# A change to a kernel

A Trainium2 kernel in raw Bass. Each change is traced through the code before it is run; then its result is given, and at the end why.

## The inputs

From the reference program:

~~~python
D_MODEL = 1024
BATCH = 1
SEQ = 256
DEPTH = 1
CTX_LEN = 256
GRID_W = 64
HEAD_DIM = 64
GQA_HEADS = 8
GQA_KV_HEADS = 2
GQA_GROUP = GQA_HEADS // GQA_KV_HEADS
DIFF_HEADS = 4
DIFF_V_DIM = 2 * HEAD_DIM
MIX_WIDTH = GQA_HEADS * HEAD_DIM + DIFF_HEADS * DIFF_V_DIM
A_Q_COLS = GQA_HEADS * HEAD_DIM
A_KV_COLS = GQA_KV_HEADS * HEAD_DIM
B_QK_COLS = DIFF_HEADS * 2 * HEAD_DIM
B_V_COLS = DIFF_HEADS * DIFF_V_DIM
QKV_COLS = A_Q_COLS + 2 * A_KV_COLS + 2 * B_QK_COLS + B_V_COLS
Q_BLOCK = 128
ROPE_THETA = 10000.0
N_EXPERTS = 32
TOP_K = 4
D_FF = D_MODEL
SWIGLU_ALPHA = 1.702
SWIGLU_LIMIT = 7.0
EXPERT_BLOCK = 128
N_MOD = 6
EPS = 1e-6
DEPTH_2 = 2
N_MIXERS = 2
N_RET = (DEPTH_2 + 1) // 2
N_S5 = DEPTH_2 // 2
RET_HEADS = 4
RET_DK = D_MODEL // RET_HEADS
RET_DV = 2 * RET_DK
RET_QK = RET_HEADS * RET_DK
RET_V = RET_HEADS * RET_DV
RET_PROJ = 2 * RET_QK + 2 * RET_V
RET_CHUNK = 128
ROPE_BASE = 10000.0
S5_GROUP = 16
S5_GROUPS = D_MODEL // S5_GROUP
S5_STATE = 64
def setup_inputs(seed=0):
    out = dict(first_inputs(seed))
    for name, value in second_inputs(seed + 1).items():
        if name != "x":
            out[name + "_2"] = value
    return out
def setup_inputs(seed=0):
    import zlib
    import numpy as np
    out = dict(_drawn_inputs(seed))
    spreads = {}
    factors = {'g_attn': 3.538,
     'gqa_q_norm': 8.0,
     'gqa_k_norm': 8.0,
     'b_router': 3.978,
     'b_in': 8.0,
     'b_out': 8.0,
     's5_lam_re_2': 64.0,
     's5_log_dt_2': 16.211,
     's5_b_re_2': 25.743,
     's5_b_im_2': 24.979,
     's5_c_re_2': 23.706,
     's5_c_im_2': 28.024,
     'ffn_conv_b_2': 5.172,
     'final_norm_g_2': 7.944,
     'diff_subln': 3.825,
     's5_lam_im_2': 5.839}
    for name, (base, spread) in spreads.items():
        noise = np.random.default_rng([zlib.crc32(name.encode()), seed]).standard_normal(out[name].shape)
        drawn = base * np.exp(spread * noise) if base else spread * noise
        out[name] = __import__('jax').numpy.asarray(drawn.astype(out[name].dtype))
    for name, factor in factors.items():
        out[name] = (out[name] * factor).astype(out[name].dtype)
    return out
~~~

## The kernel

This version passes the check below. Parts that the changes do not touch are left out, as marked.

~~~python
from contextlib import ExitStack
import numpy as np
import concourse.bass as bass
from concourse import mybir
F32 = mybir.dt.float32
I32 = mybir.dt.int32
U32 = mybir.dt.uint32
ALU = mybir.AluOpType
ACT = mybir.ActivationFunctionType
AX_X = mybir.AxisListType.X
P = 128
T = 256
TT = T // P
D = 1024
KD = D // P
# ... lines 16 to 43 left out
FF = 2816
KF = FF // P
# ... lines 46 to 60 left out
RING = 6
SLAB = 4096
BANK = 512
ARENA = 17040
# ... lines 65 to 77 left out
CONST = {}
# ... lines 79 to 89 left out
def constants():
    c = np.zeros((P, N_CONST), np.float32)
    def put(name, a):
        at, width = CONST[name]
# ... lines 94 to 99 left out
    for d in range(P):
        first = d % 32 < 16
        perm[d + 16 if first else d - 16, d] = -1.0 if first else 1.0
# ... lines 103 to 110 left out
    put("before", p[:, None] < p[None, :])
# ... lines 112 to 131 left out
MOD_KEYS = ([("ada", s) for s in range(12)] + [("ada2", 0, s) for s in range(12)]
            + [("ada2", 1, s) for s in (0, 1, 2, 3, 4, 5, 10, 11, 6, 7, 8, 9)])
MOD_NUMBER = {key: n for n, key in enumerate(MOD_KEYS)}
GROUP_END = [4, 8, 12, 16, 19, 24, 26, 32, 36]
ROWS_BANK = [4, None, 7, 0, 1, 7, 5, 4, 6]
GAP_KEYS = MOD_KEYS[19:24]
# ... lines 138 to 143 stand in the diff
SEVEN_FIRST = (1, 5, 6, 7, 2, 4, 3)
# ... lines 145 to 153 stand in the diff
    return group, n - (GROUP_END[group - 1] if group else 0)
def attention_slabs():
    keys = iter(MOD_KEYS[12:19])
    steps = [[next(keys) for _ in range(n)] for n in STEP_SLABS]
# ... lines 158 to 164 left out
def retention_steps():
# ... lines 166 to 172 left out
    return steps + [("cols", 7), ("rout", 0), ("rvar", RET_HEADS - 1), ("rout", 1)]
RET_STEPS = retention_steps()
def plan():
# ... lines 176 to 179 left out
        turn.update(among=banks, next=0)
# ... lines 181 to 199 left out
        for key in keys:
            slabs[key] = turn["chunks"]
    chunk(("norm", 1))
    for key in MOD_KEYS[:4]:
# ... lines 204 to 208 left out
    for key in SUMMED[:2]:
        slab(key, 0)
    slab("qb", 2)
    for key in SUMMED[2:4]:
        slab(key, 0)
    slab("kb", 4)
    for key in SUMMED[4:SUMMED_1]:
# ... lines 216 to 222 left out
    for t in range(STEPS):
        for group in ended:
            chunk(("cols", group))
        for key in ATT_SLABS[t]:
# ... lines 227 to 234 left out
    for key in GAP_KEYS[:2]:
# ... lines 236 to 238 left out
    for key in GAP_KEYS[2:]:
# ... lines 240 to 242 left out
    chunk(("pos", 0), ("gates", 0), ("cols", 5))
# ... lines 244 to 246 left out
    for key in MOD_KEYS[24:26]:
        slab(key, 0)
    slab(("rq", 0), 2)
    chunk(("cols", 6))
# ... lines 251 to 255 left out
        for key in SUMMED[SUMMED_1 + 2 * s:SUMMED_1 + 2 * s + 2]:
# ... lines 257 to 264 left out
    def ffn(layer):
        if layer == 0:
            slab(MOD_KEYS[32], 0)
        chunk(("norm", 5 + 2 * layer))
        if layer == 0:
# ... lines 270 to 276 stand in the diff
            if layer == 0 and s == 0:
                chunk(("cols", 8))
        for s in range(0, 8, 2):
            if layer in SEVEN_DOWN:
# ... lines 281 to 301 left out
CHUNK, BANK_OF, USE, SLABS, ROPE_USES, SLABS_1, UNITS = plan()
SLAB_KEYS = list(SLABS)
UNIT_KEYS = list(UNITS)
# ... lines 305 to 310 left out
def places():
# ... lines 312 to 317 left out
    for _, j in HELD_SLABS:
# ... lines 319 to 321 left out
    for key in SLAB_KEYS[SLABS_1:]:
# ... lines 323 to 327 left out
        at, freed[key] = queue.pop(0)
# ... lines 329 to 332 left out
SLOT, FULL, FREED, HELD = places()
# ... lines 334 to 342 left out
def transformer_blocks_kernel(nc, small, const, xT, cT, pos, w_ada, w_qkv, w_o, w_router, w_in,
# ... lines 344 to 346 left out
    with ctx:
# ... lines 348 to 351 left out
        ring = sb("ring", [P, RING, SLAB])
# ... lines 353 to 358 left out
        mod2 = sb("mod2", [P, 2, 48])
        aff = sb("aff", [P, 8, KD])
# ... lines 361 to 364 left out
        arena = sb("arena", [P, ARENA])
# ... lines 366 to 447 left out
        at = KD * T + TT * D + KD * T + KD * P
# ... lines 449 to 468 left out
        spare = consts[:, CONST["rope_perm"][0]:CONST["rope_perm"][0] + 1024]
        mod_sums += [a.rearrange("p (s n) -> p s n", n=BANK) for a in (flat(sq[:, 0:4, :]), spare, flat(ro))]
        after_decay = con("decay")
        cut = Carve(after_h2)
        val = cut(KF, T)
        after_val = cut.at
        conv = after_decay[:, 0:4 * T].rearrange("p (a b) -> p a b", b=2 * T)
        conv_t = after_decay[:, 4 * T:8 * T].rearrange("p (a b) -> p a b", b=2 * T)
        cut = Carve(after_val)
# ... lines 478 to 482 left out
        b_powers = [a.rearrange("p (c u n) -> p c u n", c=2, n=P) for a in (flat(s5_k), ring[:, HELD[2], :])]
# ... lines 484 to 492 left out
        assert cut.at <= after_val
# ... lines 494 to 496 left out
        held = [ring[:, at, :] for at in HELD]
        assert HELD[1] == HELD[0] + 1 and HELD[3] == HELD[2] + 1
        s5_g = flat(ring[:, HELD[0]:HELD[0] + 2, :]).rearrange("p (u c n) -> p u c n", u=S5_PAIRS, c=2)
        s5_c_pow = flat(ring[:, HELD[2]:HELD[2] + 2, :]).rearrange("p (u c n) -> p u c n", u=S5_PAIRS, c=2)
        at = CONST["rope_perm"][0]
        assert CONST["fold"][0] - at >= 1024
        spare = consts[:, at:at + 1024]
        c_t = [spare[:, 512 * n:512 * n + 512].rearrange("p (a b) -> p a b", b=GROUP) for n in range(2)]
        b_block = after_decay.rearrange("p (c u n) -> p c u n", c=2, n=32)
        tab_t, tab_u = spare[:, 0:BANK], spare[:, BANK:2 * BANK]
        in_frame = spare.rearrange("p (c u t) -> p c u t", c=2, t=S5_CHUNKS)
# ... lines 508 to 510 left out
        d_eye = spare.rearrange("p (u n) -> p u n", n=32)
        sum_room = flat(ring[:, HELD[2]:HELD[2] + 2, :])
        conv_sums = psum[:, 4:6, :]
# ... lines 514 to 529 stand in the diff
            w = [slab(("down", layer, s + n)) for n in range(2)]
            n = KF // 2 * P
            s3, s2, s4 = (down_sums[s // 2 % 2][:, n * i:n * i + n].rearrange("p (k m) -> p k m", m=P)
                          for i in ((0, 1, 1) if s else (0, 1, 2)))
            return {"A11": w[0][:, 0:KF:2, :], "A12": w[0][:, 1:KF:2, :], "A21": w[1][:, 0:KF:2, :],
                    "A22": w[1][:, 1:KF:2, :], "S1": w[1][:, 0:KF:2, :], "S2": s2, "S3": s3, "S4": s4}
# ... lines 536 to 538 left out
        def down_blocks():
            b = {f"B{j + 1}{l + 1}": val[:, j:KF:2, P * l:P * l + P] for j in range(2) for l in range(2)}
            return b | {f"T{n + 1}": down_tokens[:, n] for n in range(4)}
        def up_out(s, i, l):
            m = 4 * s + 2 * i
            out = val[:, m:m + 2, :] if m < KF else gates_at[s % 2][:, 2 * i:2 * i + 2, :]
            return out[:, :, P * l:P * l + P]
# ... lines 546 to 575 left out
        ring_full = [sem(f"ring_full{i}") for i in range(RING)]
        stored = sem("stored")
        acc_ready = sem("acc_ready")
# ... lines 579 to 581 left out
        rows_used = sem("modulation_rows_used")
# ... lines 583 to 585 left out
        affine_ready = sem("affine_ready")
# ... lines 587 to 640 left out
        weights_summed = sem("weights_summed")
# ... lines 642 to 653 left out
        s5_g_copied = sem("s5_g_copied")
# ... lines 655 to 696 left out
        def cols(w, n0, n1):
            return w[:, n0:n1].rearrange("(k p) n -> p k n", p=P)
        def source(key):
# ... lines 700 to 702 left out
            if kind == "ada":
                return cols(w_ada, BANK * s, BANK * s + BANK)
            if kind == "ada2":
                return cols(w_ada2[key[1]], BANK * s, BANK * s + BANK)
            if kind in QKV_COLS:
                return cols(w_qkv, *QKV_COLS[kind])
            if kind in ("wo0", "wo1"):
                n = int(kind[2])
                return cols(w_o, BANK * n, BANK * n + BANK)
            if kind in ("rq", "rk", "rv", "rg"):
                n = {"rq": 0, "rk": 2, "rv": 4, "rg": 8}[kind] + s
                return cols(w_ret, BANK * n, BANK * n + BANK)
            if kind == "rout":
                return w_rout[s]
            if kind == "up":
                return cols(w_up[key[1]], BANK * s, BANK * s + BANK)
            if kind == "down":
                return w_down[key[1], s]
            if kind == "s5in":
                return cols(w_s5in, BANK * s, BANK * s + BANK)
            assert kind == "glu"
            return cols(w_glu, BANK * s, BANK * s + BANK)
        QKV_COLS = {"qa": (0, 512), "kva": (512, 768), "qb": (768, 1280), "kb": (1280, 1792),
                    "vb": (1792, 2304)}
        def in_ring(slot, src):
            a, b = src.shape[1], src.shape[2]
            return ring[:, slot, 0:a * b].rearrange("p (a b) -> p a b", b=b)
        def in_rows(slot, k_tiles):
            return ring[:, slot, :].rearrange("p (a b) -> p a b", a=k_tiles)
        def slab(key):
            return in_ring(SLOT[key], source(key))
# ... lines 734 to 743 left out
        def read_done(ins, key):
            ins.then_inc(acc_free[BANK_OF[key]], 1)
        def copied(eng, key):
            eng.wait_ge(acc_free[BANK_OF[key]], USE[key] + 1)
        def product(key, p, m_tiles):
# ... lines 749 to 755 stand in the diff
        EARLY_KEYS = [("rout", s) for s in range(EARLY_ROUT)]
        def slab_left(eng, key):
            if key in SUMMED:
                eng.wait_ge(mod_summed, SUMMED.index(key) + 1)
            elif key in MOD_NUMBER:
                eng.wait_ge(rows_used, MOD_NUMBER[key] + 1)
# ... lines 762 to 778 left out
        NORMS = {
# ... lines 780 to 782 left out
            3: (x, h2, 3, mod2[:, 0, 0:8]),
            5: (x, h2, 4, mod2[:, 0, 24:32]),
            6: (x, h2, 5, mod2[:, 1, 0:8]),
            7: (x, h2, 6, mod2[:, 1, 24:32]),
# ... lines 787 to 811 left out
        def _(sp):
# ... lines 813 to 816 left out
            def load_slot(at, src):
                out = ring[:, at, :] if len(src.shape) == 2 else in_ring(at, src)
                sp.dma_start(out, src).then_inc(ring_full[at], 16)
# ... lines 820 to 896 left out
            with sp.If(n_jobs > 0):
                with sp.Fori(0, n_jobs) as i:
                    job = sp.value_load(jobs[0:1, bass.ds(i, 1)], min_val=0, max_val=(BLOCKS - 1) * E)
                    for j in range(6):
# ... lines 901 to 903 left out
                        sp.dma_start(ring[:, slot_at(MOE_0 + j), :], src).then_inc(again_full[j], 16)
# ... lines 905 to 921 left out
        def _(pe):
# ... lines 923 to 931 left out
            def arrived(key):
                pe.wait_ge(ring_full[SLOT[key]], FULL[key])
# ... lines 934 to 952 left out
            def seven_products(key, a, b, blocks_ready=None):
                unit, order = UNITS[key]
                n_k, m_tiles = a["A11"].shape[1], a["A11"].shape[2] // P
                def starts(p):
                    begin((key, p))
                    if PRODUCTS[p][0] in SUM_NUMBER:
                        pe.wait_ge(weights_summed, 4 * unit + SUM_NUMBER[PRODUCTS[p][0]])
# ... lines 960 to 971 left out
            def products_together(key, a, b, ks, pair_ready):
                unit, order = UNITS[key]
                for k in ks:
                    pair_ready(k)
                    for p in order:
                        of_a, of_b = PRODUCTS[p]
                        if k == ks[0]:
                            if p not in SHARES:
                                begin((key, p))
                            if of_a in SUM_NUMBER:
                                pe.wait_ge(weights_summed, 4 * unit + SUM_NUMBER[of_a])
# ... lines 983 to 1005 left out
            def h_tiles(i):
                return lambda k: pe.wait_ge(h_ready, H_BASE[i] + k + 1)
            def modulation_rows(key):
# ... lines 1009 to 1013 left out
                if group == 0:
# ... lines 1015 to 1019 left out
                    ins.then_inc(rows_used, 1)
# ... lines 1021 to 1026 left out
                ins.then_inc(rows_used, 1)
            def summed_rows(group, n0, n1):
                pe.wait_ge(mod_summed, n1)
                for n in range(n1 - n0):
                    q = n % 4
                    nc.tensor.matmul(psum[32 * q:32 * q + 32, ROWS_BANK[group], :], unit[:, 7 - n:39 - n],
                                     summed_in(n0 + n), start=(n < 4), stop=(n + 4 >= n1 - n0)
                                     ).then_inc(rows_used, 1)
# ... lines 1035 to 1241 left out
            nc.tensor.matmul(b[:, 0:E], con("before"), mask[:, 0, :], start=True, stop=True)
            nc.tensor.matmul(b[:, E:2 * E], con("ones"), mask[:, 0, :], start=True, stop=False)
            nc.tensor.matmul(b[:, E:2 * E], con("before"), mask[:, 1, :], start=False, stop=True)
# ... lines 1245 to 1275 left out
            def experts(s, halves, i, full, tile, first=False, wide=False, last_pair=False):
# ... lines 1277 to 1307 left out
                def up(j):
# ... lines 1309 to 1356 left out
            def first_full(j):
                if j == 2:
                    pe.wait_ge(early_in, 16)
                else:
                    n = SLABS_1 + j if j < 2 else MOE_0 + j
                    pe.wait_ge(ring_full[slot_at(n)], 16 * (n // RING + 1))
# ... lines 1363 to 1369 left out
            def pair_full(i):
                def full(j):
# ... lines 1372 to 1374 left out
                    else:
                        held = [h for h in HELD_SLABS if h < (i, j)]
                        pe.wait_ge(ring_full[slot_at(MOE_0 + j)], 32 * i + 16 * loads_of(j, held))
# ... lines 1378 to 1386 left out
            def loop_full(i):
                return lambda j: pe.wait_ge(ring_full[slot_at(MOE_0 + j)], i * 32 + 16 * loads_of(j, HELD_SLABS))
# ... lines 1389 to 1478 left out
            def turn_g(part):
                pe.wait_ge(s5_b_powers, part // 2 + 1)
                pe.wait_ge(s5_g_copied, part)
                for u in range(PART):
                    for c in range(2):
                        at = (2 * u + c) * P
                        ins = nc.tensor.transpose(flat(psum[:, 4:8, :])[:, at:at + P],
                                                  b_powers[part // 2][:, c, PART * (part % 2) + u, :], con("ident"))
                ins.then_inc(s5_g_turned, 1)
# ... lines 1488 to 1497 left out
            def first_blocks(layer):
                def ready(name, k):
                    if name[0] == "T":
                        n = {"T1": 1, "T3": 2, "T2": 3, "T4": 4}[name]
                        pe.wait_ge(tokens_summed, summed_tokens("up", layer, n))
                    else:
                        pe.wait_ge(h_ready, H_BASE[5 + 2 * layer] + 4 * int(name[1]) - 3 + k)
                return ready
            def last_pairs(layer):
                def ready(k):
                    pe.wait_ge(tokens_summed, summed_tokens("down", layer, (GATE_PAIRS[layer].index(k) + 1) // 2 + 1))
                return ready
            def ffn(layer):
                if layer == 0:
                    pe.wait_ge(rout_added, 1)
                    modulation_rows(MOD_KEYS[32])
# ... lines 1514 to 1519 left out
                if layer == 0:
                    turn_b()
# ... lines 1522 to 1538 stand in the diff
                            arrived(("down", layer, s + n))
                        if s:
                            seven_products(("down", layer, s), down_weights(layer, s), down_blocks())
                        else:
                            products_together(("down", layer, s), down_weights(layer, s), down_blocks(),
                                              GATE_PAIRS[layer], last_pairs(layer))
                    return
                for s in range(8):
                    features(("down", layer, s), lambda k: val[:, k, :], 1, k_tiles=KF, m_tiles=1,
                             first=(lambda k: pe.wait_ge(act_ready, 11 * layer + k // 2 + 1)) if s == 0 else None)
# ... lines 1549 to 1640 left out
        def _(act):
# ... lines 1642 to 1689 left out
            def scale_and_shift(i):
                _, out, row, shift = NORMS[i]
                act.wait_ge(affine_ready, AFFINE[i])
# ... lines 1693 to 1697 left out
            def copy_rows(group):
# ... lines 1699 to 1704 left out
                act.wait_ge(rows_used, GROUP_END[group])
                nc.scalar.activation(rows_of(group), psum[:, ROWS_BANK[group], :], ACT.Copy).then_inc(rows_copied, 1)
# ... lines 1707 to 1754 left out
            def copy_turned(t, a):
# ... lines 1756 to 1764 left out
                nc.scalar.activation(turned_at(t, a)[:, :, b * P:b * P + P], src, ACT.Copy).then_inc(pt_ready, 1)
# ... lines 1766 to 1809 left out
            def copy_bank(s, out, src, signal):
                nc.scalar.activation(out, src, ACT.Copy).then_inc(signal, 1)
# ... lines 1812 to 1858 left out
            for s in range(4):
                for t in range(TT):
# ... lines 1861 to 1863 left out
                    read_done(nc.scalar.activation(v_of_head, bank(key), ACT.Copy, accum_out=v_mean[:, n:n + 1]), key)
                    copied(act, key)
                    own.link(nc.scalar.activation(v_mean[:, 8 + n:9 + n], v_mean[:, n:n + 1], ACT.Copy,
# ... lines 1867 to 1891 left out
            for step in RET_STEPS:
# ... lines 1893 to 1900 left out
                    nc.scalar.activation(flat(sq[:, 2 * c:2 * c + 2, :]), bank(step), ACT.Square).then_inc(ret_sq, 1)
                elif kind == "rvar":
                    guess(step, rstd[:, 3 * (h % 2), :], T, 512, ret_guess)
            def copy_g(part):
                act.wait_ge(s5_g_turned, part + 1)
                for n in range(4):
                    at = PART * part + 2 * n
                    ins = nc.scalar.activation(s5_g[:, at:at + 2].rearrange("p u c n -> p (u c n)"),
                                               psum[:, 4 + n, :], ACT.Copy)
                ins.then_inc(s5_g_copied, 1)
            def copy_k():
                act.wait_ge(s5_zeroed, 1)
                act.wait_ge(s5_k_summed, 1)
                for q in range(4):
                    src = flat(psum[32 * q:32 * q + 32, 4:6, :]).rearrange("p (j n) -> p j n", n=P)
                    for lag in range(LAG):
                        ins = nc.scalar.activation(s5_k[32 * lag:32 * lag + 32, q:S5_PAIRS:4, 32 * lag:P],
                                                   src[:, :, 0:P - 32 * lag], ACT.Copy)
                ins.then_inc(s5_k_copied, 1)
            def copy_first(key, m_tiles):
                unit, _ = UNITS[key]
# ... lines 1922 to 1928 stand in the diff
                    read_done(ins, (key, 1))
            def conv_begin(layer, n):
                m = GATE_PAIRS[layer][n]
# ... lines 1932 to 1934 left out
                for p in (5, 4) if i else (2, 3):
                    copied(act, (("up", layer, s), p))
# ... lines 1937 to 1946 left out
            def copy_pairs(layer, group):
# ... lines 1948 to 1951 left out
                nc.scalar.activation(pair_copy[:, 0:2 * len(at), :], val[:, 2 * at.start:2 * at.stop, :], ACT.Copy
                                     ).then_inc(pair_copied, 1)
            def seven_up(layer):
                done = 0
                for s in range(11):
# ... lines 1957 to 1962 left out
                    copy_first(("up", layer, s), 2)
# ... lines 1964 to 1971 left out
                pair_tanh(layer, 10)
                copy_pairs(layer, 5)
# ... lines 1974 to 1980 stand in the diff
                    return
                if layer == 0:
                    act.wait_ge(s5_b_turned, 1)
                    for c in range(2):
                        ins = nc.scalar.activation(flat(b_turned[:, c]), psum[:, 4 + c, :], ACT.Copy)
                    ins.then_inc(s5_b_copied, 1)
                    copy_rows(8)
# ... lines 1988 to 1994 stand in the diff
                            copy(key, val[:, 2 * n:2 * n + 2, :])
                            continue
# ... lines 1997 to 2000 left out
                        for a in range(2):
                            k = 2 * m + a
                            ins = nc.scalar.activation(conv[:, m % 2, a * T:a * T + T], half(key, a), ACT.Identity,
                                                       scale=w[:, 2, k:k + 1], bias=b[:, k:k + 1])
# ... lines 2005 to 2012 stand in the diff
                        for lag in range(LAG):
                            out = d_lag[32 * lag:32 * lag + 32, :].rearrange("p (j q) -> p j q", q=4)[:, :, q]
                            ins = nc.scalar.activation(out, sml("s5_d")[32 * q:32 * q + 32, :], ACT.Copy)
# ... lines 2016 to 2024 left out
            for part in range(S5_PARTS):
# ... lines 2026 to 2028 left out
                for q in range(4 if part else 2):
                    for lag in range(LAG):
                        ins = nc.scalar.activation(u_lag[32 * lag:32 * lag + 32, lagged(part, q), :],
                                                   src[32 * q:32 * q + 32, :, :, lag], ACT.Copy)
                read_done(ins, key)
# ... lines 2034 to 2040 left out
            def even_lags(part):
                act.wait_ge(s5_gelu, part + 1)
                for lag in (0, 2):
                    for q in range(4):
                        ins = nc.scalar.activation(
                            y5[32 * q:32 * q + 32, 2 * part:2 * part + 2, :].rearrange("p m (t a) -> p m t a", a=LAG)
                            [:, :, :, lag], y_lag[32 * lag:32 * lag + 32, lagged(part, q), :], ACT.Copy)
# ... lines 2048 to 2074 left out
        def _(dve):
# ... lines 2076 to 2086 left out
                def add(a, b):
                    return V.tensor_tensor(a, a, b, ALU.add)
# ... lines 2089 to 2097 left out
            def norm(i):
                src, out, row, _ = NORMS[i]
# ... lines 2100 to 2117 left out
            def sum_modulation(n0, n1):
                for n in range(n0, n1):
                    key, out = SUMMED[n], summed_in(n)
                    dve.wait_ge(ring_full[SLOT[key]], FULL[key])
# ... lines 2122 to 2130 left out
            def modulation(group):
                key = ("cols", group)
                read_ready(dve, key)
                at = 16 * (group % 3)
                if group == 2:
                    src = bank(key)[:, 0:32].rearrange("p (m n) -> p n m", n=8)
                    out = mod[:, 16:48, 0].rearrange("p (n m) -> p n m", m=4)
                    b = sml("b_ada")[:, 16:48].rearrange("p (n m) -> p n m", m=4)
                    ins = V.tensor_tensor(out, src, b, ALU.add)
                elif group == 0:
                    src = bank(key)[:, 0:32].rearrange("p (m s c) -> p s m c", s=4, c=2)
                    out = mod[:, at:at + 16, :].rearrange("p (s m) c -> p s m c", m=4)
                    b = sml("b_ada")[:, at:at + 16].rearrange("p (s m) -> p s m", m=4)
                    ins = V.tensor_tensor(out, src, b.unsqueeze(3).to_broadcast([P, 4, 4, 2]), ALU.add)
                else:
                    layer, pieces = {3: (0, [(0, 4, 0)]), 4: (0, [(0, 3, 16)]), 5: (0, [(0, 5, 28)]),
                                     6: (1, [(0, 2, 0)]), 7: (1, [(0, 4, 8), (4, 6, 40)]), 8: (1, [(0, 4, 24)])}[group]
                    for n0, n1, at in pieces:
                        src = bank(key)[:, 0:32].rearrange("p (m n) -> p n m", n=8)[:, n0:n1, :]
                        width = 4 * (n1 - n0)
                        out = mod2[:, layer, at:at + width].rearrange("p (s m) -> p s m", m=4)
                        b = sml("b_ada2")[:, 48 * layer + at:48 * layer + at + width].rearrange("p (s m) -> p s m", m=4)
                        ins = V.tensor_tensor(out, src, b, ALU.add)
                        if n1 != pieces[-1][1]:
                            own.mark(ins)
                read_done(ins, key)
# ... lines 2157 to 2163 left out
            V.scalar_tensor_tensor(out=aff[:, 1, :], in0=mod[:, 8:16, 0], scalar=1.0, in1=sml("g_attn"),
                                   op0=ALU.add, op1=ALU.mult).then_inc(affine_ready, 1)
# ... lines 2166 to 2238 left out
            V.scalar_tensor_tensor(out=aff[:, 2, :], in0=mod[:, 32:40, 0], scalar=1.0, in1=sml("g_ffn"),
                                   op0=ALU.add, op1=ALU.mult).then_inc(affine_ready, 1)
# ... lines 2241 to 2285 left out
            V.tensor_tensor(top_e[:, :, 0:TOP_K], top[:, :, 0:TOP_K],
                            top[:, :, 0:1].to_broadcast([P, TT, TOP_K]), ALU.subtract).then_inc(top_ready, 1)
# ... lines 2288 to 2446 left out
            V.tensor_scalar(aff[:, 4, :], mod2[:, 0, 32:40], 1.0, None, ALU.add).then_inc(affine_ready, 1)
# ... lines 2448 to 2597 left out
            for step in RET_STEPS:
                kind, h = step[0], step[1]
                key = step
                if kind == "cols":
# ... lines 2602 to 2604 left out
                    V.tensor_scalar(aff[:, 5, :], mod2[:, 1, 8:16], 1.0, None, ALU.add).then_inc(affine_ready, 1)
# ... lines 2606 to 2617 left out
                elif kind == "ro":
# ... lines 2619 to 2623 left out
                    read_done(V.scalar_tensor_tensor(out=g, in0=bank(key), scalar=0.5, in1=g, op0=ALU.mult,
                                                     op1=ALU.mult), key)
                elif kind == "rvar":
                    read_ready(dve, key)
                    y = rstd[:, 3 * (h % 2), :]
                    read_done(refine(half(key, 0), y, rstd[:, 1, :], rstd[:, 2, :], 512, ret_guess, h + 1), key)
# ... lines 2630 to 2635 left out
            for s in range(EARLY_ROUT):
                dve.wait_ge(rout_ready, s + 1)
                for m in range(2):
                    k = 2 * s + m
                    ins = V.scalar_tensor_tensor(out=x[:, k, :], in0=psum[:, 6 + s, T * m:T * m + T],
                                                 scalar=mod2[:, 0, 16 + k:17 + k], in1=x[:, k, :],
# ... lines 2642 to 2646 left out
            for s, key in enumerate(keys):
                if s == 1:
                    add_squares(5)
                add_to_x(key, 2 * (EARLY_ROUT + s), mod2[:, 0, 16:24])
# ... lines 2651 to 2653 left out
            def first_sums(layer):
                b = up_blocks()
                def sub(out, a, c):
                    return V.tensor_tensor(b[out], b[a], b[c], ALU.subtract)
                at = summed_tokens("up", layer, 0)
                dve.wait_ge(h_ready, H_BASE[5 + 2 * layer] + 4)
                sub("T1", "B12", "B11").then_inc(tokens_summed, 1)
                dve.wait_ge(h_ready, H_BASE[5 + 2 * layer] + 8)
                sub("T3", "B22", "B12").then_inc(tokens_summed, 1)
                dve.wait_ge(tokens_summed, at + 1)
# ... lines 2664 to 2669 stand in the diff
                if len(out.shape) == 3:
                    a, src = two(a), two(src)
                else:
# ... lines 2673 to 2687 stand in the diff
                own.link(plus_product(key, 5, 1, with_sixth, with_fifth))
                own.link(plus_product(key, 5, 1, with_seventh, product(key, 5, 1)))
            def lagged_sums(layer, n):
                m = GATE_PAIRS[layer][n]
# ... lines 2692 to 2703 left out
            def finish_pair(layer, n):
                m = GATE_PAIRS[layer][n]
# ... lines 2706 to 2708 left out
                for p in (2, 3, 4, 5):
                    copied(dve, (("up", layer, m // 2), p))
# ... lines 2711 to 2714 left out
            def pair_sums(layer, group):
# ... lines 2716 to 2719 left out
                def sub(out, a, c):
                    return V.tensor_tensor(b[out], b[a], b[c], ALU.subtract)
                dve.wait_ge(pair_copied, 6 * SEVEN_DOWN.index(layer) + group + 1)
                own.link(sub("T1", "copy12", "B11"))
                own.mark(sub("T3", "B22", "copy12"))
# ... lines 2725 to 2730 stand in the diff
                    key = ("up", layer, s)
                    late = range(done, done + pairs_of(s - 1))
# ... lines 2733 to 2735 left out
                    with_sixth_product(key, 2)
# ... lines 2737 to 2739 left out
                    read_done(with_seventh_and_fifth(key, 2, up_out(s, 1, 1)), (key, 5))
                    for n in late[1:]:
                        lagged_sums(layer, n)
                    read_done(plus_product(key, 2, 2, first_product, up_out(s, 0, 0)), (key, 2))
                    read_done(plus_product(key, 4, 2, with_seventh, up_out(s, 1, 0)), (key, 4))
                    if s == 10:
                        read_done(plus_product(key, 3, 2, with_fifth, up_out(s, 0, 1)), (key, 3))
# ... lines 2747 to 2749 left out
                    if s < 10:
                        read_done(plus_product(key, 3, 2, with_fifth, up_out(s, 0, 1)), (key, 3))
                for n in range(done, 11):
                    lagged_sums(layer, n)
                    finish_pair(layer, n - 1)
                pair_sums(layer, 4)
# ... lines 2756 to 2761 stand in the diff
                        add_squares(6 + 2 * layer)
                    gate = mod2[:, layer, 40 + s:42 + s]
                    def add(p, i, l):
                        at = x[:, s + i, P * l:P * l + P]
                        read_done(V.scalar_tensor_tensor(out=at, in0=product(key, p, 1), scalar=gate[:, i:i + 1],
                                                         in1=at, op0=ALU.mult, op1=ALU.add), (key, p))
                    if s == 0:
                        sums_together(key)
                    else:
                        with_sixth_product(key, 1)
                        own.link(with_seventh_and_fifth(key, 1, product(key, 5, 1)))
                    add(5, 1, 1)
                    for p, a, i, l in ((2, first_product, 0, 0), (4, with_seventh, 1, 0), (3, with_fifth, 0, 1)):
                        own.link(plus_product(key, p, 1, a, product(key, p, 1)))
                        add(p, i, l)
                    for p in (5, 2, 4, 3):
                        copied(dve, (key, p))
                    V.memset(tiny[:, 499:500], 0.0).then_inc(down_added, 1)
# ... lines 2780 to 2793 stand in the diff
                    key = (("up", layer, n // 2), n % 2)
                    dve.wait_ge(conv_start, 22 * layer + 2 * m + 2)
                    ps = two(bank(key))
                    cv = two(conv[:, m % 2, :])
                    for lag in (1, 2):
                        for a in range(2):
# ... lines 2800 to 2803 left out
                            if lag == 2 and a == 1:
                                read_done(ins, key)
# ... lines 2806 to 2816 left out
            def add_down(layer):
                keys = [(("down", layer, s), 0) for s in range(8)]
                for s, key in enumerate(keys):
                    if s == 6:
                        add_squares(6 + 2 * layer)
                    add_to_x(key, s, mod2[:, layer, 40:48], n=1)
                x_complete(keys)
            def finish(layer, m):
                dve.wait_ge(conv_tanh, 11 * layer + m + 1)
# ... lines 2826 to 2832 stand in the diff
                dve.wait_ge(act_ready, 11 * layer + m + 1)
            ffn(0)
# ... lines 2835 to 2850 left out
            def to_frame(part):
# ... lines 2852 to 2859 left out
                own.link(V.tensor_tensor(in_frame[:, 1], in_frame[:, 1], scanned[:, 0], ALU.subtract))
# ... lines 2861 to 2864 left out
            def from_frame(part):
# ... lines 2866 to 2870 left out
                own.mark(V.tensor_tensor(out[:, 0], out[:, 0], in_frame[:, 1], ALU.subtract))
# ... lines 2872 to 2920 left out
        def _(pool):
# ... lines 2922 to 2984 left out
            for n in range(2):
                if n == 1:
                    pool.wait_ge(rows_used, len(MOD_KEYS))
# ... lines 2988 to 3070 left out
            def weight_sums(key, a, free=None):
                def add(out, x0, x1, op):
                    return G.tensor_tensor(a[out], a[x0], a[x1], op)
                n = 4 * UNITS[key][0]
                add("S3", "A11", "A21", ALU.subtract).then_inc(weights_summed, 1)
                pool.wait_ge(weights_summed, n + 1)
                add("S1", "A21", "A22", ALU.add).then_inc(weights_summed, 1)
                pool.wait_ge(weights_summed, n + 2)
                add("S2", "S1", "A11", ALU.subtract).then_inc(weights_summed, 1)
                pool.wait_ge(weights_summed, n + 3)
                if free:
                    read_ready(pool, free)
                add("S4", "A12", "S2", ALU.subtract).then_inc(weights_summed, 1)
            def in_place(key):
                pool.wait_ge(ring_full[SLOT[key]], FULL[key])
# ... lines 3086 to 3155 left out
~~~

## The check

Each version is built for the chip and then run in the instruction-level simulator with its race detector on. The run must end, and the outputs must be finite and agree with the reference within bounds. A version can fail by a data race, a semaphore race, a deadlock, NaN or inf, wrong values, a read of memory that it has not written, or a refusal by the build. The simulator fills memory that was never written with NaN and refuses most reads of bytes that still belong to an earlier tile.

## Change 1, to the kernel above

~~~diff
--- before.py
+++ after.py
@@ -138,6 +138,7 @@
 SUMMED = MOD_KEYS[4:12] + MOD_KEYS[26:32]
 SUMMED_1 = 8
 FIRST_ROWS = 4
+G_AFTER = [(5, 0), (5, 1), (6, 1), (7, 0)]
 PRODUCTS = {1: ("A11", "B11"), 2: ("A12", "B21"), 3: ("S4", "B22"), 4: ("A22", "T4"), 5: ("S1", "T1"),
             6: ("S2", "T2"), 7: ("S3", "T3")}
 SEVEN = (1, 6, 7, 5, 2, 4, 3)
@@ -145,9 +146,9 @@
 TOGETHER = (1, 2, 6, 4, 7, 3, 5)
 SHARES = {2: 1, 4: 6, 3: 7}
 SUM_NUMBER = {"S3": 1, "S1": 2, "S2": 3, "S4": 4}
-SEVEN_UP = (1,)
+SEVEN_UP = {0: range(1, 5), 1: range(11)}
 SEVEN_DOWN = (1,)
-GATE_PAIRS = {layer: [0] + [m for s in range(6, 11) for m in (2 * s - 10, 2 * s - 11)] for layer in SEVEN_UP}
+GATE_PAIRS = {1: [0] + [m for s in range(6, 11) for m in (2 * s - 10, 2 * s - 11)]}
 def group_of(key):
     n = MOD_NUMBER[key]
     group = next(g for g, end in enumerate(GROUP_END) if n < end)
@@ -270,7 +271,7 @@
             for key in MOD_KEYS[33:]:
                 slab(key, 0)
         for s in range(11):
-            if layer in SEVEN_UP:
+            if s in SEVEN_UP[layer]:
                 seven([("up", layer, s)], SEVEN if s else SEVEN_FIRST)
             else:
                 slab(("up", layer, s), 2)
@@ -514,16 +515,17 @@
         pair_copy = flat(psum[:, 6:8, :]).rearrange("p (m t) -> p m t", t=T)
         up_set = 3 * D
         down_set = 2 * KF // 2 * P
-        up_sums = [arena[:, after_val + KF // 2 * 4 * P:][:, 0:up_set], sum_room[:, 0:up_set]]
+        up_sums = [[ring[:, HELD[n], 0:up_set] for n in range(2)],
+                   [arena[:, after_val + KF // 2 * 4 * P:][:, 0:up_set], sum_room[:, 0:up_set]]]
         down_sums = [sum_room[:, 2 * SLAB - 3 * KF // 2 * P:], sum_room[:, 0:down_set]]
         gates_at = [conv.rearrange("p a (m t) -> p (a m) t", t=T), rstd]
         up_tokens = flat(sq[:]).rearrange("p (n k t) -> p n k t", n=4, t=P)
         down_tokens = arena[:, after_val:after_val + KF // 2 * 4 * P].rearrange("p (n k t) -> p n k t", n=4, t=P)
-        first_product, with_sixth, with_seventh, with_fifth = (spare[:, T * n:T * n + T] for n in range(4))
+        partial_sums = [[a[:, T * n:T * n + T] for n in range(4)] for a in (ring[:, HELD[0], up_set:], spare)]
         assert after_val + KF // 2 * 4 * P + up_set <= ARENA
         def up_weights(layer, s):
             w = slab(("up", layer, s))
-            s3, s2, s4 = (up_sums[s % 2][:, D * n:D * n + D].rearrange("p (k m) -> p k m", m=T) for n in range(3))
+            s3, s2, s4 = (up_sums[layer][s % 2][:, D * n:D * n + D].rearrange("p (k m) -> p k m", m=T) for n in range(3))
             return {"A11": w[:, 0:4, 0:T], "A12": w[:, 4:8, 0:T], "A21": w[:, 0:4, T:BANK], "A22": w[:, 4:8, T:BANK],
                     "S1": w[:, 0:4, T:BANK], "S2": s2, "S3": s3, "S4": s4}
         def down_weights(layer, s):
@@ -749,7 +751,7 @@
             at = T if UNITS[key][1] is TOGETHER and p in SHARES else 0
             return psum[:, BANK_OF[(key, p)], at:at + P * m_tiles]
         def summed_tokens(kind, layer, n):
-            before = sum(4 * (at in SEVEN_UP) + 6 * (at in SEVEN_DOWN) for at in range(layer))
+            before = sum(4 + 6 * (at in SEVEN_DOWN) for at in range(layer))
             return before + n + (4 if kind == "down" else 0)
         def ln_of(guess):
             return guess_ln if guess is guess_ready else qk_ln if guess is qk_guess else ret_ln
@@ -1522,17 +1524,18 @@
                     for key in MOD_KEYS[33:]:
                         modulation_rows(key)
                 for s in range(11):
-                    if layer in SEVEN_UP:
+                    if s in SEVEN_UP[layer]:
                         arrived(("up", layer, s))
                         seven_products(("up", layer, s), up_weights(layer, s), up_blocks(),
-                                       None if s else first_blocks(layer))
+                                       first_blocks(layer) if s == SEVEN_UP[layer][0] else None)
                         continue
                     features(("up", layer, s), lambda k: h2[:, k, :], 2,
-                             first=h_tiles(5 + 2 * layer) if s == 0 else None)
+                             first=h_tiles(5 + 2 * layer) if s == 0 else None,
+                             within=(lambda: turn_g(G_AFTER.index((s, 0)))) if (s, 0) in G_AFTER else None)
                     if layer == 0 and s == 0:
                         modulation_cols(8)
-                    if layer == 0 and 4 <= s < 8:
-                        turn_g(s - 4)
+                    if layer == 0 and (s, 1) in G_AFTER:
+                        turn_g(G_AFTER.index((s, 1)))
                 if layer in SEVEN_DOWN:
                     for s in range(0, 8, 2):
                         for n in range(2):
@@ -1922,7 +1925,7 @@
                 if unit:
                     copied(act, (UNIT_KEYS[unit - 1], 2))
                 read_ready(act, (key, 1))
-                ins = nc.scalar.activation(first_product[:, 0:P * m_tiles], product(key, 1, m_tiles), ACT.Copy)
+                ins = nc.scalar.activation(partial_sums[key[1]][0][:, 0:P * m_tiles], product(key, 1, m_tiles), ACT.Copy)
                 if UNITS[key][1] is TOGETHER:
                     ins.then_inc(first_copied, 1)
                 else:
@@ -1974,7 +1977,7 @@
             def ffn(layer):
                 norm(5 + 2 * layer, 3 * layer)
                 apply(5 + 2 * layer)
-                if layer in SEVEN_UP:
+                if layer:
                     seven_up(layer)
                     for s in range(0, 8, 2):
                         copy_first(("down", layer, s), 1)
@@ -1988,7 +1991,12 @@
                 w = sml("conv_w").rearrange("p (l c k) -> p l c k", l=2, c=3)[:, layer]
                 b = sml("conv_b").rearrange("p (l k) -> p l k", l=2)[:, layer]
                 for s in range(11):
+                    if s in SEVEN_UP[layer]:
+                        copy_first(("up", layer, s), 2)
+                        continue
                     for c in range(2):
+                        if layer == 0 and (s, c - 1) in G_AFTER:
+                            copy_g(G_AFTER.index((s, c - 1)))
                         n = 2 * s + c
                         key = (("up", layer, s), c)
                         if n < 11:
@@ -2005,8 +2013,8 @@
                             ins.then_inc(conv_start, 1)
                         if m >= 1:
                             tanh(layer, m - 1)
-                    if layer == 0 and 4 <= s < 8:
-                        copy_g(s - 4)
+                    if layer == 0 and (s, 1) in G_AFTER:
+                        copy_g(G_AFTER.index((s, 1)))
                 tanh(layer, 10)
                 if layer == 0:
                     for q in range(4):
@@ -2664,6 +2672,20 @@
                 sub("T2", "B22", "T1").then_inc(tokens_summed, 1)
                 dve.wait_ge(tokens_summed, at + 3)
                 sub("T4", "B21", "T2").then_inc(tokens_summed, 1)
+            def weight_sums(s):
+                key = ("up", 0, s)
+                a = up_weights(0, s)
+                n = 4 * UNITS[key][0]
+                def add(out, x0, x1, op):
+                    return V.tensor_tensor(a[out], a[x0], a[x1], op)
+                dve.wait_ge(ring_full[SLOT[key]], FULL[key])
+                add("S3", "A11", "A21", ALU.subtract).then_inc(weights_summed, 1)
+                dve.wait_ge(weights_summed, n + 1)
+                add("S1", "A21", "A22", ALU.add).then_inc(weights_summed, 1)
+                dve.wait_ge(weights_summed, n + 2)
+                add("S2", "S1", "A11", ALU.subtract).then_inc(weights_summed, 1)
+                dve.wait_ge(weights_summed, n + 3)
+                add("S4", "A12", "S2", ALU.subtract).then_inc(weights_summed, 1)
             def plus_product(key, p, m_tiles, a, out):
                 read_ready(dve, (key, p))
                 a, src = a[:, 0:P * m_tiles], product(key, p, m_tiles)
@@ -2673,15 +2695,18 @@
                     out = out[:, 0:P * m_tiles]
                 return V.tensor_tensor(out, src, a, ALU.add)
             def with_sixth_product(key, m_tiles):
+                first_product, with_sixth, _, _ = partial_sums[key[1]]
                 copied(dve, (key, 1))
                 read_done(plus_product(key, 6, m_tiles, first_product, with_sixth), (key, 6))
                 copied(dve, (key, 6))
             def with_seventh_and_fifth(key, m_tiles, out):
+                _, with_sixth, with_seventh, with_fifth = partial_sums[key[1]]
                 read_done(plus_product(key, 7, m_tiles, with_sixth, with_seventh), (key, 7))
                 own.link(plus_product(key, 5, m_tiles, with_sixth, with_fifth))
                 copied(dve, (key, 7))
                 return plus_product(key, 5, m_tiles, with_seventh, out)
             def sums_together(key):
+                first_product, with_sixth, with_seventh, with_fifth = partial_sums[key[1]]
                 dve.wait_ge(first_copied, 1)
                 own.link(plus_product(key, 6, 1, first_product, with_sixth))
                 own.mark(plus_product(key, 7, 1, with_sixth, with_seventh))
@@ -2725,6 +2750,7 @@
                 own.link(sub("T2", "copy22", "T1"))
                 sub("T4", "copy21", "T2").then_inc(tokens_summed, 1)
             def seven_up(layer):
+                first_product, with_sixth, with_seventh, with_fifth = partial_sums[layer]
                 first_sums(layer)
                 done = 0
                 for s in range(11):
@@ -2756,6 +2782,7 @@
                 finish_pair(layer, 10)
                 pair_sums(layer, 5)
             def seven_down(layer):
+                first_product, with_sixth, with_seventh, with_fifth = partial_sums[layer]
                 for s in range(0, 8, 2):
                     key = ("down", layer, s)
                     if s == 6:
@@ -2780,14 +2807,27 @@
                     dve.wait_ge(down_added, s // 2 + 1)
             def ffn(layer):
                 norm(5 + 2 * layer)
-                if layer in SEVEN_UP:
+                if layer:
                     seven_up(layer)
                     seven_down(layer)
                     return
-                if layer == 0:
-                    modulation(8)
-                    copied(dve, ("cols", 8))
-                    V.tensor_scalar(aff[:, 6, :], mod2[:, 1, 32:40], 1.0, None, ALU.add).then_inc(affine_ready, 1)
+                first_sums(layer)
+                dve.wait_ge(rows_used, len(MOD_KEYS))
+                weight_sums(1)
+                weight_sums(2)
+                modulation(8)
+                copied(dve, ("cols", 8))
+                V.tensor_scalar(aff[:, 6, :], mod2[:, 1, 32:40], 1.0, None, ALU.add).then_inc(affine_ready, 1)
+                _, with_sixth, with_seventh, with_fifth = partial_sums[layer]
+                for s in SEVEN_UP[layer]:
+                    key = ("up", layer, s)
+                    with_sixth_product(key, 2)
+                    read_done(with_seventh_and_fifth(key, 2, up_out(s, 1, 1)), (key, 5))
+                    read_done(plus_product(key, 2, 2, partial_sums[layer][0], up_out(s, 0, 0)), (key, 2))
+                    read_done(plus_product(key, 4, 2, with_seventh, up_out(s, 1, 0)), (key, 4))
+                    read_done(plus_product(key, 3, 2, with_fifth, up_out(s, 0, 1)), (key, 3))
+                    if s + 2 in SEVEN_UP[layer]:
+                        weight_sums(s + 2)
                 w = sml("conv_w").rearrange("p (l c k) -> p l c k", l=2, c=3)[:, layer]
                 for m in range(11):
                     n = m + 11
@@ -2826,7 +2866,11 @@
                 t, cv = conv_t[:, m % 2, :], conv[:, m % 2, :]
                 n = m
                 own.link(V.scalar_tensor_tensor(out=t, in0=t, scalar=1.0, in1=cv, op0=ALU.add, op1=ALU.mult))
-                copied(dve, (("up", layer, n // 2), n % 2))
+                if n // 2 in SEVEN_UP[layer]:
+                    for p in (2, 3, 4, 5):
+                        copied(dve, (("up", layer, n // 2), p))
+                else:
+                    copied(dve, (("up", layer, n // 2), n % 2))
                 v = flat(val[:, 2 * m:2 * m + 2, :])
                 V.scalar_tensor_tensor(out=v, in0=t, scalar=0.5, in1=v, op0=ALU.mult, op1=ALU.mult
                                        ).then_inc(act_ready, 1)
~~~

### Trace

1. Hunks in order.
 - Tables: G_AFTER names four positions. SEVEN_UP becomes a dict, with layer 0 slabs 1..4 and layer 1 all 11. GATE_PAIRS keeps layer 1 only.
 - plan(): layer 0 slabs 1..4 become seven-product units.
 - Views: layer 0 sums go in ring slots HELD[0] and HELD[1], columns 0:3072. Its four partial sums go in HELD[0], columns 3072:4096.
 - summed_tokens: 4 per layer.
 - PE: units for s=1..4; turn_g moved to (5,0), (5,1), (6,1), (7,0).
 - ACT: copy_first for s=1..4; copy_g moved.
 - DVE: first_sums(0), a wait on rows_used, its own weight_sums, a unit loop, and new waits in finish.

2. Shapes. up_set = 3·1024 = 3072, and 4·256 = 1024 more gives 4096 = SLAB, so sums and partials do not overlap. up_out(s,i,l) has m = 4s+2i, from 4 to 18, below KF = 22. The target is therefore val[m:m+2], the same tiles the old copy with n = 2s+c wrote. Shapes agree.

3. Are HELD[0] and HELD[1] free when DVE writes sums? `dve.wait_ge(rows_used, len(MOD_KEYS))` precedes weight_sums(1). Pool uses the same wait before the second half of its two-part loop, and b_powers[1] lies in HELD[2]. ACT's first write to HELD[0], copy_first for s=1, follows copy_rows(8), which waits for rows_used ≥ 36. Both writers are behind the last modulation row.

4. Unit numbers and weights_summed. Layer 0 holds units 0..3, so DVE takes the count to 16. Layer 1 starts at unit 4 and Pool waits for 17, 18, 19. Could Pool add before DVE reaches 16? The layer 1 slabs come after PE's unit 3, which waits for 16 at S4. Inside DVE, S4 of unit 0 makes 4 and S3 of unit 1 makes 5 on one in-order engine. The printed counts agree. Any further use of SEVEN_UP in Pool's left-out lines cannot be checked.

5. Token sums. first_sums(0) uses base 0 and makes 1..4; first_blocks asks for T2 at 3 first, since s=1 uses order 1,6,7,5,2,4,3. `summed_tokens("up", 1, 0)` = 4, matching layer 0's four increments and no down sums. For layer 1 down the base is 8. The counts close.

6. Deadlock? DVE does weight_sums(1), weight_sums(2), then modulation(8). Slab 2 may need slab 0's slot. PE runs slab 0 and its two chunks are copied by ACT without DVE's later work. PE's cols(8) then fills its bank, and unit 1 has its sums. Slab 3 is awaited after DVE has read every product of s=1, and slab 4 after s=2. No cycle appears in the printed lines.

7. Reuse of the sums. weight_sums(3) overwrites HELD[1] after DVE has read product 3 of s=1, the last in PE order. PE completes matmuls in program order, as the Trainium skill's TensorE page states, so S2, S3 and S4 have been read. Likewise for s=2 and s=4. copy_first for the next unit waits for product 2 of the previous one, the last reader of first_product. This closes.

8. Where does copy_g write? psum banks 4..7 hold 2048 columns, so PART·2·128 = 2048 and PART = 8. s5_g is HELD[0] and HELD[1] flattened, 256 columns per pair. Part 0 writes HELD[0] 0:2048, part 1 writes HELD[0] 2048:4096, parts 2 and 3 write HELD[1]. Part 1 therefore covers the partial sums: first 3072:3328, with_sixth 3328:3584, with_seventh 3584:3840, with_fifth 3840:4096.

9. What orders part 0? ACT runs copy_g(0) at s=5, c=1, after s5_g_turned ≥ 1, and PE issued that after chunk (5,0), behind all products of s=4. PE's reads of S2..S4 in HELD[0] are done. DVE's writes there preceded PE through weights_summed. Part 0 touches no partial. It closes.

10. What orders part 1 after DVE's last partial reads? DVE's last reads for s=4 are, in order, p5 and p2, then `plus_product(key, 4, 2, with_seventh, ...)`, then `plus_product(key, 3, 2, with_fifth, ...)`. ACT runs copy_g(1) after the c loop of s=5, waiting only for `s5_g_turned, part + 1` = 2. PE's turn_g(1) waits for s5_b_powers ≥ 1 and s5_g_copied ≥ 1, neither a signal of those DVE reads.

11. Could PE have learned of them through the banks? begin of (5,0) and (5,1) waits for the earlier use of their banks. turn_g fills banks 4..7 with no wait on acc_free, so the accumulators rotating beside it should be banks 0..3; the plan's list is left out. With four, the sequence 1,6,7,5,2,4,3,(5,0),(5,1),(6,0),(6,1) makes (5,0) wait for p5's reader and (5,1) for p2's. p4 is awaited only by (6,0) and p3 only by (6,1). With three banks p3 would still be unawaited at (5,1).

12. Could ACT itself have waited? For s=5 it copies n=10 to val and then takes n=11, m=0, the first conv; DVE's loop on m starts from ACT's conv_start, so ACT precedes DVE there. copy_first(4) waited only for s=3's product 2. The new `copied` waits for products 2..5 are in finish, on DVE. A few ACT wait lines are left out, but no printed signal follows the reads of p4 and p3 and reaches ACT before copy_g(1).

13. Other moves. copy_g(2) and copy_g(3) write HELD[1], last read by PE for s=3, well behind. finish reads val after copied for p2..p5 of s=1..4. PSUM reads by DVE of fp32 products use one PSUM operand and one SBUF operand, both legal.

14. Weighing. Counts, shapes and progress hold. The exposed place is ACT writing HELD[0] 2048:4096 in copy_g(1) while DVE's reads of with_seventh and with_fifth for s=4 are not shown to precede it. The forecast is a data race there; the doubt is the hidden bank list and ACT's few hidden waits.

Verdict before the run: it fails with a data race (chance of passing: 39 in 100).

### Result

The version failed with a data race.

~~~text
RaceCondition: Single-core race (core 0)
WRITE(ring) without proper synchronization with prior op READ(ring) which is DVE instruction #1171, but this WRITE is only synchronized with DVE instructions through #1170.
Prior Instruction I-9577 : DVE TensorTensor wait:S[acc_ready]>=128 out=[dt.float32@arena_set+6656:[[17040, 128], [256, 2], [1, 128]]] in=[dt.float32@psum_set+1536:[[4096, 128], [1, 256]], dt.float32@ring_set+7680:[[24576, 128], [1, 256]]] op=AluOpType.add  update:S[acc_free3]++1
Current Instruction I-6838 : ACT Activation out=[dt.float32@ring_set+7680:[[24576, 128], [1, 512]]] in=[dt.float32@psum_set+3584:[[4096, 128], [1, 512]], 0, 1, 0] func=ActivationFunctionType.Copy  update:S[s5_g_copied]++1
~~~

## Trying a fix

Step 10 names this fault: DVE #1171 is s=4's product 4, reading `with_seventh` at HELD[0] column 3584 (`ring_set+7680`), and ACT I-6838 is `copy_g(1)` at n=3. ACT must await products 4 and 3; only part 1 overwrites their partial sums.

~~~diff
--- before.py
+++ after.py
@@ -1907,4 +1907,7 @@
             def copy_g(part):
                 act.wait_ge(s5_g_turned, part + 1)
+                if part == 1:
+                    for p in (4, 3):
+                        copied(act, (("up", 0, 4), p))
                 for n in range(4):
                     at = PART * part + 2 * n
~~~

Both late DVE reads signal `acc_free` through `read_done`, and `copied` now holds ACT for them, so part 1 no longer overwrites live partial sums. Their products and `copy_first` precede this wait, so no cycle appears. Later increments of those banks follow the counted ones. The main remaining risk is a second fault in layer 1, where Pool's loop is left out. Chance of passing: 85 in 100.

The patched version passed the check.

The pass confirms that awaiting both reads clears the race; the patched version was not run on a chip. It cures the fault. DVE issues product 3's add last, in order, so the wait on product 3 alone likely covers both reads. The waits stand before all four copies of part 1, though only the last, at `n` = 3, writes over `with_seventh` and `with_fifth`. The printed lines show no other place to mend.

## Why change 1 failed

The rule, from code and message: a write needs a wait that covers the last reader on another engine. `copy_g` waited only for `s5_g_turned`, and the message shows that this write was ordered behind DVE only through #1170, one instruction short of the read of `with_seventh`. That accumulator reuse gave this order is inferred, since the bank list is left out.

In the passing kernel layer 0 had no seven-product unit, so no partial sums lay in that slot. The Trainium skill's overview says engines are ordered only by semaphores and that unsynced access is a real hazard, so a chip could read overwritten partials (not run).

The trace in hindsight. The forecast before the run was right. Steps 8, 10 and 11 decided it and hold. Step 11's bank list and step 12's ACT waits rested on left-out lines; the message settles both for the read of `with_seventh`. Step 10's second exposed read, `with_fifth` by product 3, is not named by the message; the patched version awaits that read too. Step 4 leaves Pool's hidden use of SEVEN_UP open; the patched version's pass gives no sign of trouble there.

To carry over. When scratch moves into a buffer that another engine later fills, find the last read of the scratch and check that a wait on the filling engine covers that read, since accumulator reuse may order only earlier ones.
